# A change to a kernel

A Trainium2 kernel in raw Bass. Each change is traced through the code before it is run; then its result is given, and at the end why.

## The inputs

From the reference program:

~~~python
D_MODEL = 1024
BATCH = 1
SEQ = 256
DEPTH = 1
D_MIX = D_MODEL
HEAD_DIM = 64
D_RWKV = D_MIX // 2
D_NSA = D_MIX - D_RWKV
RWKV_HEADS = D_RWKV // HEAD_DIM
NSA_Q_HEADS = D_NSA // HEAD_DIM
NSA_KV_HEADS = 2
NSA_GROUP = NSA_Q_HEADS // NSA_KV_HEADS
D_KV = NSA_KV_HEADS * HEAD_DIM
LORA_W = 64
LORA_A = 64
LORA_G = 128
RWKV_SIZES = (D_RWKV, D_RWKV, D_RWKV, LORA_W, LORA_A, LORA_G)
N_RWKV_COLS = sum(RWKV_SIZES)
CMP_BLOCK = 32
CMP_STRIDE = 16
CMP_HIDDEN = 256
SEL_BLOCK = 64
SEL_TOPK = 16
WINDOW = 512
Q_BLOCK = 128
NSA_SIZES = (D_NSA, D_KV, D_KV, D_KV, D_KV, D_KV, D_KV, 3 * NSA_Q_HEADS)
N_NSA_COLS = sum(NSA_SIZES)
N_IN = N_RWKV_COLS + N_NSA_COLS
D_FF = -(-8 * D_MODEL // (3 * 256)) * 256
NORM_EPS = 1e-6
GN_EPS = 64e-5
NEG = -1e30
BIG = 1e30
DEPTH_2 = 2
EPS = 1e-6
BLOCK_Q = 128
D_FF_2 = 2816
GLA_HEADS = 4
GLA_DK = 64
GLA_DV = 128
GLA_GATE_RANK = 16
GLA_GATE_NORMALIZER = 16.0
GLA_CHUNK = 64
FOX_HEADS = 8
FOX_DH = 64
DSA_HEADS = 16
DSA_DH = 64
def setup_inputs(seed=0):
    out = dict(first_inputs(seed))
    for name, value in second_inputs(seed + 1).items():
        if name != "x":
            out[name + "_2"] = value
    return out
def setup_inputs(seed=0):
    import zlib
    import numpy as np
    out = dict(_drawn_inputs(seed))
    spreads = {}
    factors = {'rwkv_k_k': 2.725,
     'rwkv_lnx_w': 2.933,
     'rwkv_lnx_b': 4.095,
     'nsa_pe_k': 5.528,
     'gla_b_gate_2': 5.475,
     'gla_norm_g_2': 3.893,
     'mla_kv_norm_g_2': 8.0,
     'final_norm_g_2': 2.73}
    for name, (base, spread) in spreads.items():
        noise = np.random.default_rng([zlib.crc32(name.encode()), seed]).standard_normal(out[name].shape)
        drawn = base * np.exp(spread * noise) if base else spread * noise
        out[name] = __import__('jax').numpy.asarray(drawn.astype(out[name].dtype))
    for name, factor in factors.items():
        out[name] = (out[name] * factor).astype(out[name].dtype)
    return out
~~~

## The kernel

This version passes the check below. Parts that the changes do not touch are left out, as marked.

~~~python
from contextlib import ExitStack
import numpy as np
import concourse.bass as bass
from concourse import mybir
F32 = mybir.dt.float32
F32R = mybir.dt.float32r
U8 = mybir.dt.uint8
ALU = mybir.AluOpType
ACT = mybir.ActivationFunctionType
AX = mybir.AxisListType
P = 128
T, D = 256, 1024
TT, KC = T // P, D // P
F = 2816
FC = F // P
HD = 64
SLOT = 3 * 1024
RING = 4
NC_CMP, CMP_STRIDE = 15, 16
LEVELS = 7
DECAY = float(np.exp(-0.5))
# ... lines 22 to 25 left out
BASE = {}
NSLOTS = 0
for _name, _n in SLOTS:
    BASE[_name] = NSLOTS
# ... lines 30 to 38 left out
NCONST = 0
# ... lines 40 to 42 left out
MASKS = 512 + 2 * LEVELS * P
IN_ITEMS = ([("col", 0), ("col", 1)] + [("col", b) for b in range(2, 6)] + [("zw", j) for j in range(4)]
            + [("za", j) for j in range(4)] + [("g", j) for j in range(4)] + [("col", b) for b in range(6, 22)]
            + [("tok", 0), ("tok", 1), ("gate", 0)])
EVEN_ITEMS = ([("small", 0)] + [("col", b) for b in range(4)] + [("gz", 0), ("gz", 1)]
              + [("col", b) for b in range(4, 16)]
              + [("tok", t, n) for n in range(3) for t in range(TT)])
ODD_ITEMS = ([("ki", 0)] + [("ckv", t) for t in range(TT)] + [("small", t) for t in range(TT)]
             + [("qi", j) for j in range(4)] + [("q", j) for j in range(8)])
UKV_ITEMS = [("kh", j) for j in range(8)] + [("vh", t, n) for t in range(TT) for n in range(2)]
FIRST = COL["reverse"][0]
RWKV_UNITS = 16
QUADS = RWKV_UNITS // 4
def build(nc, x_in, wstream, gains, consts_in, masks_in, scratch, out):
    ctx = ExitStack()
    with ctx:
        at = {}
        def sb(name, shape, dt=F32):
            at[name] = nc.sbuf_base
            return ctx.enter_context(nc.sbuf_tensor(name, shape, dt))
        def over(name, shape, under, skip=0):
# ... lines 64 to 70 stand in the diff
                 "ynT_ps ynT_ev cmp_z cmp_h cmp_row cmp_hT cmp_hact cmp_kv cmp_ready gates_ready gates_ps gate_tok "
# ... lines 72 to 77 left out
        xn = sb("xn", [P, TT, D])
        uT = sb("uT", [P, KC, T])
        yT = sb("yT", [P, KC, T])
        gb = sb("gb", [P, 2, D])
        ring = sb("ring", [P, RING, SLOT])
        ffb = sb("ffb", [P, 4, T])
        cst = sb("cst", [P, NCONST])
        msk = sb("msk", [P, MASKS], U8)
        small = sb("small", [P, 256])
        WK = 20480
        wk = sb("wk", [P, WK])
        ps = [ctx.enter_context(nc.psum_tensor(f"ps{i}", [P, 512], F32)) for i in range(8)]
        def C(name, lo=0, hi=None):
            o, n = COL[name]
            return cst[:, o + lo:o + (n if hi is None else hi)]
        def W(off, *shape):
            n = int(np.prod(shape))
            a = wk[:, off:off + n]
            if len(shape) == 2:
                a = a.rearrange("p (a b) -> p a b", b=shape[1])
            if len(shape) == 3:
                a = a.rearrange("p (a b c) -> p a b c", b=shape[1], c=shape[2])
            return a
        ident = C("ident")
        w_gu = over("w_gu", [P, 2, 2, 2 * D], "wk")
# ... lines 103 to 110 stand in the diff
        sg = wk[:, 12 * D:12 * D + 2 * T].rearrange("p (a b) -> p a b", a=2)
        ss, rstd = small[:, 0:2], small[:, 2:4]
# ... lines 113 to 117 left out
        tmp = W(5120, 4, T)
# ... lines 119 to 122 left out
        E1, E2, E3, cs = W(10240, 4, T), W(11264, 4, T), W(12288, 4, T), W(13312, 4, T)
# ... lines 124 to 126 left out
        csp = W(16384, 4, T)
# ... lines 128 to 205 left out
        cT = W(14592, 2, T)
# ... lines 207 to 213 stand in the diff
            if it[0] == "tok" and it[1] == 1:
                USED["even"][n] = [[16, 17], [18, 19, 20], [21, 22, 23]][it[2]]
# ... lines 216 to 222 stand in the diff
        for k, items in (("in", IN_ITEMS), ("even", EVEN_ITEMS), ("odd", ODD_ITEMS), ("ukv", UKV_ITEMS)):
            IB[k] = n
            n += len(items)
        PIECES = [[(0, 1, 3, 7), None, (1, 1, 6, 4)], [(0, 1, 7, 7), None, (1, 1, 8, 4)],
                  [(0, 0, 9, 7), (0, 1, 10, 7), (1, 0, 11, 7), (1, 1, 12, 4)]]
# ... lines 228 to 245 stand in the diff
                for j in range(RING):
                    sp.wait_ge(s[f"free{j}"], r + 1)
                    sp.dma_start(ring[:, j, :],
                                 wstream[bass.ds(r * RING + (RING + j), 1)].rearrange("a p n -> p (a n)")
                                 ).then_inc(s[f"land{j}"], 16)
            for i in range(RING * (rounds + 1), NS):
# ... lines 252 to 258 stand in the diff
            return ring[:, i % RING, :]
        @block.tensor
        def _(pe):
            def land(i):
                pe.wait_ge(s[f"land{i % RING}"], 16 * (i // RING + 1))
            def mm(o, l, r, start=True, stop=True):
                return pe.matmul(o, l, r, start=start, stop=stop, skip_group_check=True)
# ... lines 266 to 282 stand in the diff
                    for k in range(KC):
# ... lines 284 to 331 left out
            def out_proj(o, b):
# ... lines 333 to 358 left out
                pe.sem_inc(s["op_acc"], 1)
            def item(q):
# ... lines 361 to 382 stand in the diff
                for k in range(KC):
                    for n, (a, b) in enumerate(PASSES):
                        last = mm(bank[:, 0:T], w[a][:, k, f:f + P], uT_r[b][:, k, :],
                                  k == 0 and n == 0, k == KC - 1 and n == 2)
                return last
            def tok_split(kind, bank, blk, t, lo, hi):
                w = parts(kind, blk)
                for k in range(KC):
                    for n, (a, b) in enumerate(PASSES):
                        last = mm(bank[:, 0:hi - lo], uT_r[b][:, k, t * P:(t + 1) * P], w[a][:, k, lo:hi],
                                  k == 0 and n == 0, k == KC - 1 and n == 2)
                return last
# ... lines 395 to 399 left out
            def freed(n, i):
                pe.wait_ge(s["item_ps"], n)
                pe.sem_inc(s[f"free{i % RING}"], 1)
            def w_in():
                b = BASE["w_in"]
                for n, it in enumerate(IN_ITEMS):
# ... lines 406 to 423 stand in the diff
                    if it == ("g", 3):
# ... lines 425 to 663 left out
            def odd_in():
# ... lines 665 to 704 left out
                for n, it in enumerate(UKV_ITEMS):
# ... lines 706 to 713 left out
                    else:
                        _, t, half = it
# ... lines 716 to 721 left out
                    last.then_inc(s["item_ps"], 1)
                    if it == ("kh", 7) or it == ("vh", 1, 1):
# ... lines 724 to 730 stand in the diff
            rwkv()
            attention("nsa", "cmp_ready", 2, {6: lambda: rwkv_T(0), 18: lambda: rwkv_T(1), 32: lambda: piece(0, 0)})
            out_proj(0, BASE["w_out"])
            norm_T(1)
            ffn(0)
            norm_T(3)
            ffn(1)
            norm_T(4)
            mm(ps[7][0:16, 0:384], C("t5")[0:32, :], C("t5_onehot")[0:32, :]).then_inc(s["t5_ps"], 1)
            pe.wait_ge(s["t5_sb"], 1)
            even_in()
            gla()
            tok_T(ogla, 2)
            attention("fox", "gla_ready", 2, {14: lambda: piece(1, 0)})
            out_proj(1, BASE["even_out"])
            norm_T(5)
            ffn(2)
            norm_T(6)
            ffn(3)
            norm_T(7)
            odd_in()
            attention("dsa", "item_ev", IB["ukv"] + len(UKV_ITEMS), {16: lambda: piece(2, 0), 24: lambda: piece(2, 1)})
            out_proj(2, BASE["odd_out"])
            norm_T(8)
            ffn(4)
        @block.scalar
        def _(act):
            cnt = {}
            ready = dict.fromkeys(names, 0)
            def A(ins, name="a_step", n=1):
                cnt[name] = cnt.get(name, 0) + n
                ins.then_inc(s[name], n)
# ... lines 763 to 789 stand in the diff
                        c0, t = 4 * (i % 2), i // 2
                        act.copy(uT_r[0][:, c0:c0 + 4, t * P:(t + 1) * P],
                                 ps[4 + i][:, :].rearrange("p (c n) -> p c n", c=4)).then_inc(s["uT_hi"], 1)
# ... lines 793 to 810 stand in the diff
                if q + c >= 2:
                    act.wait_ge(s["gu_ps"], r + (q + c - 1))
                act.copy(w_gu[:, c % 2, 0, :], slot(i)[:, 0:2 * D]).then_inc(s["hi_a"], 1)
            def hi_b(f, c, r=0):
# ... lines 815 to 838 left out
            def w_in():
                for n, it in enumerate(IN_ITEMS):
                    q = IB["in"] + n
                    act.wait_ge(s["item_ps"], q + 1)
                    bank = ps[4 + q % 4][:, 0:T]
                    name, j = it
                    if name == "col" and j < 14:
# ... lines 846 to 851 stand in the diff
# ... lines 852 to 874 left out
                    else:
                        A(act.copy(glT[0:24, :], bank[0:24, :]), "item_ev")
# ... lines 877 to 896 stand in the diff
# ... lines 897 to 1053 left out
            def odd_in():
                for n, it in enumerate(ODD_ITEMS):
# ... lines 1056 to 1060 left out
                    if it[0] == "q":
                        A(act.mul(oqT[:, j, :], bank, HD ** -0.5), "item_ev")
                        hi_after("odd", n)
                        for m in (2 * j, 2 * j + 1):
                            K = P * (m // 8 + 1)
# ... lines 1066 to 1088 left out
                for n, it in enumerate(UKV_ITEMS):
# ... lines 1090 to 1096 left out
                    else:
# ... lines 1098 to 1106 stand in the diff
            compress()
            rwkv()
            attention("nsa", {34: lambda: piece(0, 0)})
            out_proj(0, BASE["w_out"])
            norm(1)
            ffn(0)
            norm(2)
            norm(3)
            ffn(1)
            norm(4)
            act.wait_ge(s["t5_ps"], 1)
            A(act.copy(ffb[0:16, 0:2, :].rearrange("p a b -> p (a b)")[:, 0:384], ps[7][0:16, 0:384]), "t5_sb")
            act.dma_start(scratch, ffb[0:16, 0:2, :].rearrange("p a b -> p (a b)")[:, 0:384]).then_inc(s["t5_out"], 16)
            even_in()
            gla()
            attention("fox", {15: lambda: piece(1, 0)})
            out_proj(1, BASE["even_out"])
            act.wait_ge(s["t5_out"], 16)
            norm(5)
            ffn(2)
            norm(6)
            ffn(3)
            norm(7)
            act.dma_start(bias16, bass.AP(scratch.tensor, 0, [[1, P], [384, 16], [1, T]])).then_inc(s["t5_in"], 16)
            odd_in()
            attention("dsa", {18: lambda: piece(2, 0), 26: lambda: piece(2, 1)})
            out_proj(2, BASE["odd_out"])
            norm(8)
            ffn(4)
            norm(9)
        @block.gpsimd
        def _(gp):
            cnt = {}
            def G(ins, name="g_step"):
                cnt[name] = cnt.get(name, 0) + 1
                ins.then_inc(s[name], 1)
                gp.wait_ge(s[name], cnt[name])
            def rsqrt(o, i, scale, eps, name):
                n = i.shape[1]
                G(gp.tensor_scalar(o, i, scale, eps, ALU.mult, ALU.add))
                G(gp.tensor_tensor(o, o, C("neg_half", 0, n), ALU.pow), name)
# ... lines 1148 to 1161 stand in the diff
            gp.wait_ge(s["item_ps"], IB["in"] + len(IN_ITEMS))
            G(gp.memset(AA4[3], 0.0))
            gp.wait_ge(s["ab_ready"], 1)
            for k in range(3):
                G(gp.memset(AA4[k], 0.0), "id_ready")
            for t in range(TT):
                gp.wait_ge(s["var_ready"], t + 1)
                rsqrt(small[:, 96 + 8 * t:104 + 8 * t], small[:, 112 + 8 * t:120 + 8 * t], 1.0 / HD, 64e-5, "grs_ready")
            norm(1)
            norm(2)
            norm(3)
            norm(4)
            for k in fkT:
                G(gp.memset(k, 0.0), "pads_ready")
            gp.wait_ge(s["item_ps"], IB["even"] + len(EVEN_ITEMS))
            G(gp.memset(gA, 0.0), "id_ready")
            G(gp.memset(gS, 0.0), "id_ready")
            for t in range(TT):
                gp.wait_ge(s["var_ready"], 2 + t + 1)
                rsqrt(small[:, 128 + 4 * t:132 + 4 * t], small[:, 136 + 4 * t:140 + 4 * t], 1.0 / P, 1e-6, "grs_ready")
            norm(5)
            norm(6)
            norm(7)
            G(gp.memset(kiT, 0.0), "pads_ready")
            G(gp.memset(khT[0], 0.0), "pads_ready")
            gp.wait_ge(s["xT_ps"], 4 * TN[7] + 4)
            G(gp.memset(khT[1], 0.0), "pads_ready")
            gp.wait_ge(s["c_ss"], 2)
            rsqrt(small[:, 90:92], small[:, 88:90], 1.0 / 256, 1e-6, "c_rs")
            norm(8)
            norm(9)
        @block.vector
        def _(v):
            cnt = {}
            def V(ins, name="v_step"):
                cnt[name] = cnt.get(name, 0) + 1
                ins.then_inc(s[name], 1)
                v.wait_ge(s[name], cnt[name])
            def norm(n, dst=None):
# ... lines 1201 to 1220 stand in the diff
                        c0, t = 4 * (i % 2), i // 2
                        v.tensor_tensor(uT_r[1][:, c0:c0 + 4, t * P:(t + 1) * P],
                                        ps[4 + i][:, :].rearrange("p (c n) -> p c n", c=4),
                                        uT_r[0][:, c0:c0 + 4, t * P:(t + 1) * P].bitcast(F32),
                                        ALU.subtract).then_inc(s["uT_lo"], 1)
                if n == 4:
                    v.wait_ge(s["small_hi"], 1)
# ... lines 1228 to 1234 stand in the diff
                v.tensor_tensor(view(ring_r), view(ring), w_h[kind][blk // 3 % 2][:, :, f:f + P].bitcast(F32),
                                ALU.subtract).then_inc(s["lo_blk"], 1)
            def lo_a(f, c, r=0):
                q, i = FC * f, BASE[f"ffn{f}"] + c
                v.wait_ge(s["hi_a"], r + (q + c + 1))
                v.tensor_tensor(w_gu[:, c % 2, 1, :], slot(i)[:, 0:2 * D], w_gu[:, c % 2, 0, :].bitcast(F32),
                                ALU.subtract).then_inc(s["lo_a"], 1)
            def lo_b(f, c, r=0):
                q, i = FC * f, BASE[f"ffn{f}"] + c
                v.wait_ge(s["hi_b"], r + (q + c + 1))
                v.tensor_tensor(w_dn[:, c % 2, 1, :], slot(i)[:, 2 * D:3 * D], w_dn[:, c % 2, 0, :].bitcast(F32),
# ... lines 1246 to 1252 stand in the diff
                        xs = x[:, t, half * 512:(half + 1) * 512]
                        V(v.scalar_tensor_tensor(xs, ps[2 * t + half][:, :], scale, xs, ALU.mult, ALU.add),
                          "x_done" if half else "v_step")
            def ffn(f, scale):
# ... lines 1257 to 1261 left out
                    v.tensor_tensor(h, h, ps[4 + c % 2][:, T:2 * T], ALU.mult).then_inc(s["h_mul"], 1)
# ... lines 1263 to 1265 left out
                    v.tensor_copy(hr[:, 0, :], h).then_inc(s["h_hi"], 1)
                    v.wait_ge(s["h_hi"], r + (n + 1))
                    v.tensor_tensor(hr[:, 1, :], h, hr[:, 0, :].bitcast(F32), ALU.subtract).then_inc(s["h_ready"], 1)
# ... lines 1269 to 1276 left out
                with v.Fori(0, 4 * LOOPS, 4) as r:
                    for j in range(4):
# ... lines 1279 to 1285 stand in the diff
                dst = [lora[:, 0, :], lora[:, 1, :]] + [m[:, j, :] for m in (pk, pr, pv) for j in range(4)]
                def shift(js):
                    for j in js:
                        v.wait_ge(s["item_ev"], IB["in"] + order[j] + 1)
                        V(v.tensor_tensor(dst[j], raw[:, j % 4, 0:256], raw[:, j % 4, 1:257], ALU.subtract))
# ... lines 1291 to 1317 stand in the diff
                        V(v.tensor_tensor_scan(cs[:, c, tk], C("ones"), sgm[:, c, tk], 0.0, ALU.mult, ALU.add))
                V(v.tensor_tensor(csp, cs, sgm, ALU.subtract))
                mid = cs.rearrange("p c (t n) -> p (c t) n", t=2)
                V(v.tensor_scalar(small[:, 32:40], mid[:, :, 63], DECAY, None, ALU.mult))
# ... lines 1322 to 1328 stand in the diff
                    re = lambda a: a[:, c, :].rearrange("p (t n) -> p t n", t=2)
# ... lines 1330 to 1389 left out
                V(v.tensor_tensor(yT[:, 0:4, tk], yT[:, 0:4, tk], gg[:, :, tk], ALU.mult), "rwkv_ready")
# ... lines 1391 to 1395 left out
            def attention(kind, beside, before_last):
# ... lines 1397 to 1418 left out
                for i in range(n):
# ... lines 1420 to 1422 left out
                    K = a["K"]
# ... lines 1424 to 1432 left out
            def piece(o, j):
                v.wait_ge(s["y_hi"], Y0[o] + j + 1)
                if PIECES[o][j] is None:
                    ins = v.tensor_tensor(uT_r[1][:, 0:4, :], yT[:, 0:4, :], uT_r[0][:, 0:4, :].bitcast(F32),
                                          ALU.subtract)
                else:
                    t, half, _, bank = PIECES[o][j]
                    at_ = (slice(None), slice(4 * half, 4 * half + 4), slice(t * P, (t + 1) * P))
                    ins = v.tensor_tensor(uT_r[1][at_], ps[bank][:, :].rearrange("p (c n) -> p c n", c=4),
# ... lines 1442 to 1453 left out
            def out_proj(o, b):
                if o == 2:
                    piece(o, 2)
                w_lo(o, b, 2)
# ... lines 1458 to 1464 stand in the diff
                v.wait_ge(s["item_ev"], IB["even"] + EVEN_ITEMS.index(("gz", 1)) + 1)
# ... lines 1466 to 1476 left out
                for c in range(2):
                    for t in range(TT):
                        tk = slice(t * P, (t + 1) * P)
# ... lines 1480 to 1525 left out
            def odd_in():
# ... lines 1527 to 1532 left out
                for t in range(TT):
                    K = P * (t + 1)
                    for h in range(8):
# ... lines 1536 to 1542 left out
                        rl, sc = idxs[:, n % 2, 0:K], score[:, 0:K]
# ... lines 1544 to 1552 left out
                    V(v.tensor_scalar(sc, sc, -2e38, NEG, ALU.is_gt, ALU.mult))
                    V(v.tensor_tensor(selm[:, t, 0:K], sc, causal, ALU.add), "sel_ready")
            norm(0)
            w_in()
            rwkv()
            compress()
            attention("nsa", {8: lambda: rwkv_out(0), 20: lambda: rwkv_out(1), 35: lambda: piece(0, 0)},
                      lambda: first_parts(0, BASE["w_out"]))
            out_proj(0, BASE["w_out"])
            norm(1)
            ffn(0, 1.0)
            norm(2, x)
            norm(3)
            ffn(1, 0.5)
            norm(4)
            even_in()
            gla()
            attention("fox", {15: lambda: piece(1, 0)}, lambda: first_parts(1, BASE["even_out"]))
            out_proj(1, BASE["even_out"])
            norm(5)
            ffn(2, 0.5)
            norm(6)
            ffn(3, 0.5)
            norm(7)
            odd_in()
            attention("dsa", {19: lambda: piece(2, 0), 27: lambda: piece(2, 1)}, lambda: first_parts(2, BASE["odd_out"]))
            out_proj(2, BASE["odd_out"])
            norm(8)
            ffn(4, 0.5)
            norm(9, x)
def column_blocks(w, cols, width=3 * P):
# ... lines 1584 to 1601 left out
    w_in, od, ev = i["w_in"][0], i["odd_w_in_2"][0], i["even_w_in_2"][0]
# ... lines 1603 to 1629 left out
    wstream = np.stack(slots)
    assert wstream.shape == (NSLOTS, P, SLOT)
    gains = [i["norm1_g"][0], i["norm2_g"][0], i["norm_f_g"]] + [i["norm_g_2"][a, b] for a in range(2) for b in range(3)]
    gains = np.concatenate(gains + [i["final_norm_g_2"]])
    gains = np.ascontiguousarray(np.broadcast_to(gains, (P, gains.size)))
# ... lines 1635 to 1681 left out
    scratch = nc.dram_tensor("t5_row", (16, 384), F32, kind="Internal").ap()
# ... lines 1683 to 1686 left out
~~~

## The check

Each version is built for the chip and then run in the instruction-level simulator with its race detector on. The run must end, and the outputs must be finite and agree with the reference within bounds. A version can fail by a data race, a semaphore race, a deadlock, NaN or inf, wrong values, a read of memory that it has not written, or a refusal by the build. The simulator fills memory that was never written with NaN and refuses most reads of bytes that still belong to an earlier tile.

## Change 1, to the kernel above

~~~diff
--- before.py
+++ after.py
@@ -64,7 +64,7 @@
             return nc.alloc_sbuf_tensor_at(name, shape, F32R, offset=at[under] + 4 * skip)
         names = ("x0_loaded x1_loaded first_loaded consts_loaded masks_loaded masks_ready gain0 gain1 land0 land1 land2 land3 free0 free1 free2 free3 "
                  "a_step v_step g_step ss_ready rstd_ready xn_ready x_done xT_ps uT_a uT_v "
-                 "acc0_done gu_ps silu_ready h_mul h_hi h_ready gu_done down_done hi_a hi_b lo_a lo_b hi_blk lo_blk small_hi small_lo uT_hi uT_lo rwkv_ready y_hi y_lo wo_hi wo_lo op_chunk op_acc item_ps item_ev "
+                 "acc0_done gu_ps silu_ready h_mul h_hi h_ready gu_done down_done hi_a hi_b lo_a lo_b hi_blk lo_blk small_hi small_lo gate_hi gate_lo uT_hi uT_lo rwkv_ready y_hi y_lo wo_hi wo_lo op_chunk op_acc item_ps item_ev "
                  "shift_ready lora_in raw_free kk_sq n2_ps kk_clamped kk_sqrt kk_n2_read rk_ready bon_ps "
                  "bonus_read pads_ready eye_ready csm_ready e_ready scan_in ab_ready tok_ps tok_ev id_ready A_ps A_read "
                  "P_ps P_ev dM_ps M_ready rhs_ps rhs_ev sa_ps sa_ev y_ps s_ps y_ev s_ev var_ready grs_ready yn_ready "
@@ -103,8 +103,10 @@
         w_dn = over("w_dn", [P, 2, 2, D], "wk", 8 * D)
         h_r = over("h_r", [P, 2, 2, T], "ffb")
         ring_r = over("ring_r", [P, RING, SLOT], "ring")
-        w_h = {"even": [over(f"even_h{i}", [P, KC, 3 * P], "wk", o) for i, o in enumerate((9728, 17408))],
+        w_h = {"even": [over(f"even_h{i}", [P, KC, 3 * P], "wk", o) for i, o in enumerate((17408, 9728))],
+               "in": [over("in_h", [P, KC, 3 * P], "wk", 6144)] * 2,
                "odd": [over(f"odd_h{i}", [P, KC, 3 * P], "wk", o) for i, o in enumerate((4096, 9216))]}
+        w_gate = [over(f"gate_w{i}", [P, KC * 24], "wk", 9216 + KC * 24 * i) for i in range(2)]
         w_small = [over(f"even_small{i}", [P, KC * 40], "wk", 14336 + KC * 40 * i) for i in range(2)]
         wo_h = [over(f"out_h{i}", [P, SLOT], "wk", o) for i, o in enumerate((13312, 12800, 12288))]
         uT_r = [over("uT_h", [P, KC, T], "uT"), over("uT_l", [P, KC, T], "yT")]
@@ -207,7 +209,9 @@
         score = W(15104, T)
         bias16 = W(15360, 16, T)
         csc = W(7680, T)
-        USED = {"even": [[] for _ in EVEN_ITEMS], "odd": [[] for _ in ODD_ITEMS]}
+        USED = {"in": [{"col": [it[1]], "tok": [22, 23] if it[1] else []}.get(it[0], []) for it in IN_ITEMS],
+                "even": [[] for _ in EVEN_ITEMS], "odd": [[] for _ in ODD_ITEMS]}
+        LOOK = {"in": 3, "even": 6, "odd": 6}
         for n, it in enumerate(EVEN_ITEMS):
             if it[0] == "col":
                 USED["even"][n] = [it[1]]
@@ -216,7 +220,7 @@
         for n, it in enumerate(ODD_ITEMS):
             USED["odd"][n] = {"ki": [0], "ckv": [1, 2] if it[1] else [], "qi": [3 + it[1]], "q": [7 + it[1]]}.get(it[0], [])
         BLOCKS = {k: sum(len(b) for b in u) for k, u in USED.items()}
-        PB = {"even": 0, "odd": BLOCKS["even"]}
+        PB = {"in": 0, "even": BLOCKS["in"], "odd": BLOCKS["in"] + BLOCKS["even"]}
         UN = {k: att_units(k) for k in ("nsa", "fox", "dsa")}
         UB = {"nsa": 0, "fox": len(UN["nsa"]), "dsa": len(UN["nsa"]) + len(UN["fox"])}
         IB, n = {}, 0
@@ -228,18 +232,22 @@
         Y0, YT0 = [0, 3, 6], [0, 2, 4]
         MIX = [(onsa, 4), (ofox, 4), (odsa, 0)]
         TN = {n: i for i, n in enumerate([0, 1, 3, 4, 5, 6, 7, 8])}
-        SPLIT_OF = {n: i for i, n in enumerate([1, 3, 4, 5, 6, 7, 8])}
-        PROJ_OF = {4: "even", 7: "odd"}
+        SPLIT_OF = TN
+        PROJ_OF = {0: "in", 4: "even", 7: "odd"}
         FFN_OF = {1: 0, 3: 1, 5: 2, 6: 3, 8: 4}
+        AHEAD = {1: 1, 2: 3, 4: 4, 5: 5, 6: 6, 8: 8}
+        kind_slot = {"in": "w_in", "even": "even_in", "odd": "odd_in"}.get
         LOOPS = (FC - 6) // 4
         @block.sync
         def _(sp):
             for t in range(TT):
                 sp.dma_start(x[:, t, :], x_in[t * P:(t + 1) * P, :]).then_inc(s[f"x{t}_loaded"], 16)
             for i in range(RING):
+                sp.dma_start(ring[:, i, :], wstream[i]).then_inc(s[f"land{i}"], 16)
                 if i == 1:
-                    sp.wait_ge(s["consts_loaded"], 16)
-                sp.dma_start(ring[:, i, :], wstream[i]).then_inc(s[f"land{i}"], 16)
+                    sp.dma_start(cst[:, FIRST:NCONST], consts_in[:, FIRST:NCONST]).then_inc(s["consts_loaded"], 16)
+            sp.dma_start(W(10240, MASKS), masks_in).then_inc(s["masks_loaded"], 16)
+            sp.dma_start(gb[:, 1, :], gains[:, D:2 * D]).then_inc(s["gain1"], 16)
             NS = NSLOTS
             rounds = (NS - RING) // RING
             with sp.Fori(0, rounds) as r:
@@ -252,7 +260,7 @@
                 sp.wait_ge(s[f"free{i % RING}"], i // RING)
                 sp.dma_start(ring[:, i % RING, :], wstream[i]).then_inc(s[f"land{i % RING}"], 16)
             for t in range(TT):
-                sp.wait_ge(s["xn_ready"], 2 * 9 + t + 1)
+                sp.wait_ge(s["xn_ready"], 4 * 9 + 2 * t + 2)
                 sp.dma_start(out[t * P:(t + 1) * P, :], x[:, t, :]).then_inc(s["stored"], 16)
             sp.wait_ge(s["stored"], 16 * TT)
         def slot(i):
@@ -266,17 +274,13 @@
             def norm_T(n):
                 k = TN[n]
                 for t in range(TT):
-                    pe.wait_ge(s["xn_ready"], 2 * n + t + 1)
                     for half in range(2):
+                        pe.wait_ge(s["xn_ready"], 4 * n + 2 * t + half + 1)
                         for c in range(4):
                             last = pe.transpose(ps[4 + 2 * t + half][:, c * P:(c + 1) * P],
                                                 xn[:, t, (4 * half + c) * P:(4 * half + c + 1) * P], ident)
                         last.then_inc(s["xT_ps"], 1)
-                if n:
-                    pe.wait_ge(s["uT_lo"], 4 * (SPLIT_OF[n] + 1))
-                else:
-                    pe.wait_ge(s["uT_a"], 2)
-                    pe.wait_ge(s["uT_v"], 2)
+                pe.wait_ge(s["uT_lo"], 4 * (SPLIT_OF[n] + 1))
             PASSES = [(0, 0), (1, 0), (0, 1)]
             def gate_up(j):
                 for m in range(2):
@@ -361,22 +365,9 @@
                 if q >= 4:
                     pe.wait_ge(s["item_ev"], q - 3)
                 return ps[4 + q % 4]
-            def col_block(bank, b, blk):
-                i = b + blk // 3
-                if blk % 3 == 0:
-                    land(i)
-                w = slot(i).rearrange("p (k f) -> p k f", k=KC)
-                for k in range(KC):
-                    last = mm(bank[:, 0:T], w[:, k, (blk % 3) * P:(blk % 3 + 1) * P], uT[:, k, :], k == 0, k == KC - 1)
-                return last
-            def tok_block(bank, i, t, lo, hi):
-                w = slot(i).rearrange("p (k f) -> p k f", k=KC)
-                for k in range(KC):
-                    last = mm(bank[:, 0:hi - lo], uT[:, k, t * P:(t + 1) * P], w[:, k, lo:hi], k == 0, k == KC - 1)
-                return last
             def parts(kind, blk):
                 pe.wait_ge(s["lo_blk"], PB[kind] + blk + 1)
-                i = (BASE[kind + "_in"] + blk // 3) % RING
+                i = (BASE[kind_slot(kind)] + blk // 3) % RING
                 return w_h[kind][blk // 3 % 2], ring_r[:, i, :].rearrange("p (k f) -> p k f", k=KC)
             def col_split(kind, bank, blk):
                 w, f = parts(kind, blk), blk % 3 * P
@@ -406,18 +397,20 @@
                     q = IB["in"] + n
                     bank = item(q)
                     if it[0] == "col":
-                        last = col_block(bank, b, it[1])
+                        last = col_split("in", bank, it[1])
                     elif it[0] in ("zw", "za", "g"):
                         if it == ("zw", 0):
+                            pe.wait_ge(s["consts_loaded"], 16)
                             pe.wait_ge(s["lora_in"], 3)
                         src = {"zw": "w2", "za": "a2", "g": "g2"}[it[0]]
                         last = mm(bank[:, 0:T], C(src, it[1] * P, (it[1] + 1) * P), tg if it[0] == "g" else td)
                     elif it[0] == "tok":
-                        last = tok_block(bank, b + 7, it[1], P, 3 * P)
+                        last = tok_split("in", bank, 23, it[1], P, 3 * P)
                     else:
-                        w = C("gate_w").rearrange("p (k n) -> p k n", k=KC)
                         for k in range(KC):
-                            last = mm(bank[0:24, 0:T], w[:, k, :], uT[:, k, :], k == 0, k == KC - 1)
+                            for m, (a, p) in enumerate(PASSES):
+                                last = mm(bank[0:24, 0:T], w_gate[a][:, 24 * k:24 * k + 24], uT_r[p][:, k, :],
+                                          k == 0 and m == 0, k == KC - 1 and m == 2)
                     last.then_inc(s["item_ps"], 1)
                     if (it[0] == "col" and it[1] % 3 == 2) or it == ("tok", 1):
                         freed(q + 1, b + 7 if it[0] == "tok" else b + it[1] // 3)
@@ -724,7 +717,6 @@
                         freed(q + 1, b if it[0] == "kh" else b + 1)
             pe.wait_ge(s["first_loaded"], 16)
             norm_T(0)
-            pe.wait_ge(s["consts_loaded"], 16)
             w_in()
             compress()
             rwkv_tok()
@@ -763,27 +755,26 @@
                 act.wait_ge(s[name], cnt[name])
             def gain(n):
                 if n >= 2:
-                    act.wait_ge(s["xn_ready"], 2 * (n - 1))
+                    act.wait_ge(s["xn_ready"], 4 * (n - 1))
                 act.dma_start(gb[:, n % 2, :], gains[:, n * D:(n + 1) * D]).then_inc(s[f"gain{n % 2}"], 16)
             def norm(n):
+                if n in AHEAD:
+                    if AHEAD[n] == 4:
+                        hi_block("even", 0)
+                    else:
+                        hi_a(FFN_OF[AHEAD[n]], 0)
                 for t in range(TT):
                     if n:
                         act.wait_ge(s["x_done"], 2 * (n - 1) + t + 1)
                     else:
                         act.wait_ge(s[f"x{t}_loaded"], 16)
-                    A(act.activation(xn[:, t, :], x[:, t, :], ACT.Square, accum_out=ss[:, t:t + 1]), "ss_ready")
+                    A(act.activation(xn[:, t, :], x[:, t, :], ACT.Square, scale=D ** -0.5, accum_out=ss[:, t:t + 1]),
+                      "ss_ready")
                 if 1 <= n <= 8:
                     gain(n + 1)
-                if n == 0:
-                    for t in range(TT):
-                        act.wait_ge(s["xT_ps"], 2 * t + 1)
-                        A(act.copy(uT[:, 0:4, t * P:(t + 1) * P],
-                                   ps[4 + 2 * t][:, :].rearrange("p (c n) -> p c n", c=4)), "uT_a")
                 if n in SPLIT_OF:
                     k = TN[n]
-                    if n in FFN_OF:
-                        hi_a(FFN_OF[n], 0)
-                    else:
+                    if n in (0, 7):
                         hi_block(PROJ_OF[n], 0)
                     for i in range(4):
                         act.wait_ge(s["xT_ps"], 4 * k + i + 1)
@@ -793,18 +784,18 @@
                 if n == 4:
                     act.copy(w_small[0][:, :], C("even_small")).then_inc(s["small_hi"], 1)
                 if n in PROJ_OF:
-                    for blk in range(1, 6):
+                    for blk in range(1, LOOK[PROJ_OF[n]]):
                         hi_block(PROJ_OF[n], blk)
             def hi_block(kind, blk):
-                i = BASE[kind + "_in"] + blk // 3
+                i = BASE[kind_slot(kind)] + blk // 3
                 act.wait_ge(s[f"land{i % RING}"], 16 * (i // RING + 1))
                 f = blk % 3 * P
                 act.copy(w_h[kind][blk // 3 % 2][:, :, f:f + P],
                          slot(i).rearrange("p (k f) -> p k f", k=KC)[:, :, f:f + P]).then_inc(s["hi_blk"], 1)
             def hi_after(kind, n):
                 for blk in USED[kind][n]:
-                    if blk + 6 < BLOCKS[kind]:
-                        hi_block(kind, blk + 6)
+                    if blk + LOOK[kind] < BLOCKS[kind]:
+                        hi_block(kind, blk + LOOK[kind])
             def hi_a(f, c, r=0, rr=0):
                 q, i = FC * f, BASE[f"ffn{f}"] + c
                 act.wait_ge(s[f"land{i % RING}"], rr + 16 * (i // RING + 1))
@@ -846,6 +837,9 @@
                         if j >= 4:
                             act.wait_ge(s["raw_free"], j - 3)
                         A(act.copy(raw[:, j % 4, 1:257], bank), "item_ev")
+                        if j == 5:
+                            act.wait_ge(s["consts_loaded"], 16)
+                            act.copy(w_gate[0][:, :], C("gate_w")).then_inc(s["gate_hi"], 1)
                         if j == 1:
                             act.wait_ge(s["shift_ready"], 2)
                             A(act.activation(td[0:64, :], lora[0:64, 0, :], ACT.Tanh), "lora_in")
@@ -877,20 +871,23 @@
                     if it == ("col", 7):
                         act.wait_ge(s["kk_clamped"], 1)
                         A(act.activation(tmp, tmp, ACT.Sqrt), "kk_sqrt")
-                    if it == ("col", 14):
-                        decays()
-                        act.wait_ge(s["pads_ready"], 3)
+                    hi_after("in", n)
+                    if name == "col" and 14 <= j < 18:
+                        if j == 14:
+                            act.wait_ge(s["csm_ready"], 1)
+                            act.wait_ge(s["masks_ready"], 1)
+                            act.wait_ge(s["pads_ready"], 3)
+                        decays(j - 14)
                 A(act.activation(glT[0:24, :], glT[0:24, :], ACT.Sigmoid), "gates_ready")
-            def decays():
-                act.wait_ge(s["csm_ready"], 1)
-                for c in range(4):
-                    for t in range(TT):
-                        tk = slice(t * P, (t + 1) * P)
-                        i = 2 * c + t
-                        for o, src, sc, b0 in ((E1, cs, -DECAY, 32), (E2, cs, DECAY, 40), (E3, csp, -DECAY, 32)):
-                            act.activation(o[:, c, tk], src[:, c, tk], ACT.Exp, scale=sc,
-                                           bias=small[:, b0 + i:b0 + i + 1]).then_inc(s["e_ready"], 1)
-                act.activation(small[:, 48:52], small[:, 52:56], ACT.Exp, scale=-DECAY).then_inc(s["e_ready"], 1)
+            def decays(c):
+                for t in range(TT):
+                    tk = slice(t * P, (t + 1) * P)
+                    i = 2 * c + t
+                    for o, src, sc, b0 in ((E1, cs, -DECAY, 32), (E2, cs, DECAY, 40), (E3, csp, -DECAY, 32)):
+                        act.activation(o[:, c, tk], src[:, c, tk], ACT.Exp, scale=sc,
+                                       bias=small[:, b0 + i:b0 + i + 1]).then_inc(s["e_ready"], 1)
+                if c == 3:
+                    act.activation(small[:, 48:52], small[:, 52:56], ACT.Exp, scale=-DECAY).then_inc(s["e_ready"], 1)
             def rwkv():
                 dsts = [vtok[:, 0, :], vtok[:, 1, :], bktok[:, 0, :], bktok[:, 1, :]]
                 for n in range(2):
@@ -1098,9 +1095,6 @@
                         A(act.copy(vh[:, it[1], it[2] * 512:(it[2] + 1) * 512], bk[:, :]), "item_ev")
             act.dma_start(cst[:, 0:FIRST], consts_in[:, 0:FIRST]).then_inc(s["first_loaded"], 16)
             gain(0)
-            act.dma_start(cst[:, FIRST:NCONST], consts_in[:, FIRST:NCONST]).then_inc(s["consts_loaded"], 16)
-            act.dma_start(W(5120, MASKS), masks_in).then_inc(s["masks_loaded"], 16)
-            gain(1)
             act.wait_ge(s["first_loaded"], 16)
             norm(0)
             w_in()
@@ -1148,14 +1142,14 @@
             def norm(n):
                 for t in range(TT):
                     gp.wait_ge(s["ss_ready"], 2 * n + t + 1)
-                    rsqrt(rstd[:, t:t + 1], ss[:, t:t + 1], 1.0 / D, 1e-6, "rstd_ready")
+                    rsqrt(rstd[:, t:t + 1], ss[:, t:t + 1], 1.0, 1e-6, "rstd_ready")
             G(gp.memset(raw[:, :, 0:1], 0.0), "scan_in")
             G(gp.memset(zk[:, 2, :], 0.0), "scan_in")
             G(gp.memset(zv[:, 2, :], 0.0), "scan_in")
             gp.wait_ge(s["first_loaded"], 16)
             norm(0)
             gp.wait_ge(s["masks_loaded"], 16)
-            G(gp.tensor_copy(msk[:], W(5120, MASKS)), "masks_ready")
+            G(gp.tensor_copy(msk[:], W(10240, MASKS)), "masks_ready")
             for k in (ksT, kwT, kcT[:]):
                 G(gp.memset(k, 0.0), "pads_ready")
             G(gp.memset(Sst, 0.0))
@@ -1201,20 +1195,15 @@
                 v.wait_ge(s[f"gain{n % 2}"], 16 * (n // 2 + 1))
                 for t in range(TT):
                     v.wait_ge(s["rstd_ready"], 2 * n + t + 1)
-                    V(v.scalar_tensor_tensor((xn if dst is None else dst)[:, t, :], x[:, t, :], rstd[:, t:t + 1],
-                                             gb[:, n % 2, :], ALU.mult, ALU.mult), "xn_ready")
+                    for half in range(2):
+                        hs = slice(half * 512, (half + 1) * 512)
+                        V(v.scalar_tensor_tensor((xn if dst is None else dst)[:, t, hs], x[:, t, hs], rstd[:, t:t + 1],
+                                                 gb[:, n % 2, hs], ALU.mult, ALU.mult), "xn_ready")
                     if n == 2:
                         v.sem_inc(s["x_done"], 1)
-                if n == 0:
-                    for t in range(TT):
-                        v.wait_ge(s["xT_ps"], 2 * t + 2)
-                        V(v.tensor_copy(uT[:, 4:8, t * P:(t + 1) * P],
-                                        ps[5 + 2 * t][:, :].rearrange("p (c n) -> p c n", c=4)), "uT_v")
                 if n in SPLIT_OF:
                     f = SPLIT_OF[n]
-                    if n in FFN_OF:
-                        lo_a(FFN_OF[n], 0)
-                    else:
+                    if n in (0, 7):
                         lo_block(PROJ_OF[n], 0)
                     for i in range(4):
                         v.wait_ge(s["uT_hi"], 4 * f + i + 1)
@@ -1228,7 +1217,7 @@
                     v.tensor_tensor(w_small[1][:, :], C("even_small"), w_small[0][:, :].bitcast(F32),
                                     ALU.subtract).then_inc(s["small_lo"], 1)
             def lo_block(kind, blk):
-                i = (BASE[kind + "_in"] + blk // 3) % RING
+                i = (BASE[kind_slot(kind)] + blk // 3) % RING
                 v.wait_ge(s["hi_blk"], PB[kind] + blk + 1)
                 f = blk % 3 * P
                 view = lambda r: r[:, i, :].rearrange("p (k f) -> p k f", k=KC)[:, :, f:f + P]
@@ -1246,7 +1235,12 @@
                                 ALU.subtract).then_inc(s["lo_b"], 1)
                 v.wait_ge(s["lo_b"], r + (q + c + 1))
                 v.sem_inc(s[f"free{i % RING}"], 1)
-            def residual(scale, first, n, last, m):
+            def residual(scale, first, n, last, m, norm_next):
+                if norm_next in AHEAD:
+                    if AHEAD[norm_next] == 4:
+                        lo_block("even", 0)
+                    else:
+                        lo_a(FFN_OF[AHEAD[norm_next]], 0)
                 for t, (sem, k) in enumerate(((first, n), (last, m))):
                     v.wait_ge(s[sem], k)
                     for half in range(2):
@@ -1279,7 +1273,7 @@
                         step(2 + j, r)
                 for c in range(2 + 4 * LOOPS, FC):
                     step(c)
-                residual(scale, "acc0_done", f + 1, "down_done", q + FC)
+                residual(scale, "acc0_done", f + 1, "down_done", q + FC, (2, 4, 6, 7, 9)[f])
             def w_in():
                 v.wait_ge(s["scan_in"], 3)
                 order = {j: n for n, it in enumerate(IN_ITEMS) if it[0] == "col" for j in [it[1]]}
@@ -1291,27 +1285,46 @@
                         V(v.scalar_tensor_tensor(dst[j], dst[j], C("mu", j, j + 1), raw[:, j % 4, 1:257],
                                                  ALU.mult, ALU.add), "shift_ready")
                         v.sem_inc(s["raw_free"], 1)
-                shift(range(0, 6))
+                        if j == 10:
+                            v.wait_ge(s["gate_hi"], 1)
+                            v.tensor_tensor(w_gate[1][:, :], C("gate_w"), w_gate[0][:, :].bitcast(F32),
+                                            ALU.subtract).then_inc(s["gate_lo"], 1)
+                lo_block("in", 1)
+                lo_block("in", 2)
+                for j in range(6):
+                    shift([j])
+                    lo_block("in", j + 3)
                 for c in range(4):
                     V(v.tensor_scalar(kk[:, c, :], pk[:, c, :], C("k_k", c, c + 1), None, ALU.mult))
-                v.wait_ge(s["masks_ready"], 1)
                 V(v.tensor_tensor(tmp, kk, kk, ALU.mult), "kk_sq")
+                lo_block("in", 9)
                 v.wait_ge(s["n2_ps"], 1)
                 for c in range(2):
                     V(v.tensor_scalar(tmp[:, 2 * c:2 * c + 2, :], ps[c][:, :].rearrange("p (a b) -> p a b", a=2),
                                       1e-24, None, ALU.max), "kk_clamped" if c else "v_step")
-                shift(range(6, 8))
+                shift([6])
+                lo_block("in", 10)
+                shift([7])
                 v.wait_ge(s["kk_sqrt"], 1)
-                V(v.reciprocal(tmp, tmp))
+                for c in range(4):
+                    V(v.reciprocal(tmp[:, c, :], tmp[:, c, :]))
+                    if c == 1:
+                        lo_block("in", 11)
                 V(v.tensor_tensor(kk, kk, tmp, ALU.mult))
+                shift([8])
+                lo_block("in", 12)
                 for c in range(4):
                     V(v.tensor_scalar(tmp[:, c, :], agm[:, c, :], -1.0, C("k_a", c, c + 1), ALU.add, ALU.mult))
                 V(v.scalar_tensor_tensor(kp, tmp, 1.0, pk, ALU.add, ALU.mult))
-                shift(range(8, 10))
+                shift([9])
+                lo_block("in", 13)
                 for c in range(4):
                     V(v.scalar_tensor_tensor(tmp[:, c, :], pr[:, c, :], C("r_k", c, c + 1), kp[:, c, :],
                                              ALU.mult, ALU.mult), "rk_ready" if c == 3 else "v_step")
-                shift(range(10, 12))
+                shift([10])
+                lo_block("in", 14)
+                shift([11])
+                lo_block("in", 15)
                 for c in range(4):
                     for t in range(TT):
                         tk = slice(t * P, (t + 1) * P)
@@ -1322,7 +1335,12 @@
                 V(v.tensor_scalar(small[:, 40:48], mid[:, :, 63], -DECAY, None, ALU.mult))
                 V(v.tensor_tensor(small[:, 52:56], cs[:, :, 127], cs[:, :, 63], ALU.subtract))
                 V(v.tensor_tensor(small[:, 52:56], small[:, 52:56], cs[:, :, 191], ALU.add), "csm_ready")
-                shift(range(12, 14))
+                for j in range(12, 14):
+                    shift([j])
+                    lo_block("in", j + 4)
+                for blk in range(18, BLOCKS["in"]):
+                    lo_block("in", blk)
+                v.wait_ge(s["item_ps"], IB["in"] + len(IN_ITEMS))
                 v.wait_ge(s["e_ready"], 25)
                 arv = arT.rearrange("p c t (w n) -> p c t w n", w=2)
                 for c in range(4):
@@ -1458,7 +1476,7 @@
                 piece(o, len(PIECES[o]) - 1)
                 for c in range(3, KC):
                     w_lo(o, b, c)
-                residual(1.0, "op_acc", 2 * o + 1, "op_acc", 2 * o + 2)
+                residual(1.0, "op_acc", 2 * o + 1, "op_acc", 2 * o + 2, (1, 5, 8)[o])
             def even_in():
                 for blk in range(1, 10):
                     lo_block("even", blk)
~~~

### Trace

1. Hunks in order.
 - Names: `gate_hi`, `gate_lo` added.
 - Overlays: `even_h` offsets swapped; `in_h` at wk 6144, one buffer listed twice; `w_gate` at 9216 and 9408.
 - `USED`, `LOOK`, `PB` gain "in"; `SPLIT_OF = TN`; `AHEAD` is new.
 - SP: issues consts, masks (now `W(10240, MASKS)`) and gain 1; the `consts_loaded` wait between ring loads goes; output wait is `4 * 9 + 2 * t + 2`.
 - PE: `norm_T` per half; `w_in` uses split weights; gate uses `w_gate`; the consts wait moves to `("zw", 0)`.
 - ACT: `gain` count, `AHEAD` prefetch, Square scale, `hi_block("in")`, gate copy, `decays` per c.
 - Pool: rsqrt scale 1.0, masks source.
 - DVE: halves in `norm`, `residual` prefetch, `w_in` interleave, final `item_ps` wait.

2. `xn_ready` now rises 4 per norm. `norm_T(0)`, t=0, half 0 waits 1; t=1, half 1 waits 4; n=8, t=1, half 1 waits 36. SP's last wait is 36+2+2=40, all of norm 9. `gain(n)` runs in norm n-1 and waits 4(n-1), covering norms 0 to n-2, hence the last reader of that gb half. Norm 2 adds 4 as well, and `v.sem_inc(s["x_done"], 1)` follows two awaited `V` calls. Counts agree.

3. Norm 0 now splits: 4 `uT_hi`, 4 `uT_lo`, 4 `xT_ps`. TN gives 0→0, 1→1, 3→2, 8→7, so norm 1 waits `uT_lo` 8 after norm 0's 4. Could item 0 write ps[4] while the split reads it? PE waits `uT_lo` 4; DVE's subtract read each bank and itself waited `uT_hi`, so both readers are finished.

4. Block schedule for "in". BLOCKS = 22 columns + [22, 23] = 24. ACT makes blocks 0, 1, 2 in norm 0; item col j then makes j+3; col 19 makes 22 and col 20 makes 23. DVE's order is 0, 1, 2, 3 to 8, 9, 10, 11, 12, 13, 14, 15, 16, 17, 18 to 23: monotone and complete. Does hi_block(3) overwrite part 0 of `in_h` too early? ACT passed `item_ps` of col 0, and PE had waited `lo_blk` 1, so both PE and DVE have read it. Blocks 22 and 23 lie at columns 128 to 383 of slot 7, matching `tok_split(..., P, 3 * P)`.

5. Deadlock by hand.
 - Col 1: ACT waits `shift_ready` 2 before its hi_block(4); DVE does shift 1 before lo 4, and lo 3 needs only col 0.
 - lo 9 needs col 6, which needs `raw_free` 3 and lo 6; six shifts are done. `kk_sq` precedes lo 9, so PE can pass `("g", 3)`.
 - Col 7's `kk_clamped` comes before DVE asks for lo 10.
 - lo 15 needs col 12, hence `raw_free` 9; twelve shifts are done.
 - lo 17 needs col 14: `hi_after` precedes the `csm_ready` wait, and `csm_ready` itself precedes shift 12.
 - The new `item_ps` wait follows lo 23, the last thing PE needs from DVE on the printed lines.
 No cycle appears; lines 852 to 874 are left out.

6. Masks. MASKS = 512+14·128 = 2304, so wk 10240 to 12544, overlapping E1, E2 and part of E3. ACT waits `masks_ready` before `decays(0)`. DVE's dropped wait guarded `tmp` at 5120 to 6144, which masks no longer touch. DVE's later mask use follows `e_ready` 25, so it still follows `masks_ready`. `e_ready`: 4·2·3+1 = 25.

7. Constants. PE used to wait `consts_loaded` before all items. Now ACT waits at j == 5 before reading `gate_w`, and PE waits before zw. DVE's `k_k` read follows lo 8, which waits `hi_blk` 9; ACT posts that after its j == 5 wait. Shift 0 to 5 read `C("mu")` earlier. That is ordered only if mu lies before "reverse", in the first part: DVE inherits `first_loaded` through `rstd_ready`. The column table is left out, so this stays undecided.

8. `gate_lo` is incremented by DVE after shift 10, and no line waits on it. Does PE read `w_gate[1]` too soon? The gate item comes after both tok items, and `parts("in", 23)` waits `lo_blk` 24. Block 23's subtract is issued on DVE long after the gate subtract, with many awaited operations between. The Trainium skill's PSUM page calls the VectorE queue strict FIFO and says engine-attached increments fire on completion. Its Vector page says a held-back start is no visibility fence for an immediately following read, and names one intervening DVE operation as enough to remove that hazard; here there are dozens. `w_gate[0]` was waited for by DVE through `gate_hi`, so it is covered by the same chain. What remains open is whether the race detector credits completion order across different DVE semaphores. The printed slot release is similar: `lo_b` alone is awaited before `free` is raised, though `lo_a` read the same slot earlier.

9. Prefetch. ACT norm 1, 2, 5, 6, 8 call `hi_a` for ffn 0, 1, 2, 3, 4, and norm 4 calls `hi_block("even", 0)`. DVE's residuals pass 1, 5, 8 and 2, 4, 6, 7, 9, the same set. For ffn 1, q=22, c=0 waits `gu_ps` 21, so chunk 20, the last user of half 0, is over. `even_h0` at 17408 to 20480 clears w_gu (0 to 8192), w_dn (8192 to 12288) and sg (to 12800), which the swap makes possible. Which attention buffers share 0 to 4096 during out_proj is left out.

10. Values: Square with scale D^-0.5 sums to the mean, so rsqrt scale 1.0 plus 1e-6 is the same norm. The gate passes (0,0), (1,0), (0,1) match the other split matmuls, start only at k=0, m=0. gain1's first increment comes from SP; ACT's next on it follows norm 1's reads, ordered. F32R outputs and operand shapes mirror `w_small`.

11. Weighing: no certain fault on the printed lines. The riskiest new access is PE's read of `w_gate[1]` without `gate_lo`; `pe.wait_ge(s["lo_blk"], PB[kind] + blk + 1)` for block 23 closes it through DVE order. Second is mu before `consts_loaded`. If either is rejected, a data race comes first; the forecast is a pass.

Verdict before the run: it passes the check (chance of passing: 64 in 100).

### Result

The version passed the check.

## Why change 1 passed

A near version deadlocked:

~~~text
DeadlockException: Deadlock detected!
simulate(): machine quiescent with 48 timeline(s) still parked — deadlock:
  core 0 I-11867: parked on SemWait { wait: SyncWait { sync_type: semaphore, id: 113, ant_name: Some("free1"), wait_mode: sem_ge_reg, wait_value: None, wait_reg: Some("SP_tmp_82") }, receive_overhead_ns: 0 }
  core 0 I-256: parked on SemWait { wait: SyncWait { sync_type: semaphore, id: 139, ant_name: Some("lo_blk"), wait_mode: sem_ge_imm, wait_value: Some(5), wait_reg: None }, receive_overhead_ns: 29 }
~~~

From that version to this one (the hunks that bear on the fault; 17 others are left out):

~~~diff
--- before.py
+++ after.py
@@ -1334,6 +1293,6 @@
                 lo_block("in", 2)
                 for j in range(6):
+                    shift([j])
                     lo_block("in", j + 3)
-                    shift([j])
                 for c in range(4):
                     V(v.tensor_scalar(kk[:, c, :], pk[:, c, :], C("k_k", c, c + 1), None, ALU.mult))
~~~

The tightest spot is the start of DVE's `w_in`, where block splitting is interleaved with the token shifts. For `("col", 1)` ACT runs `act.wait_ge(s["shift_ready"], 2)` before `hi_after("in", n)`, and that `hi_after` makes block 4, the fifth `hi_blk`. DVE's `lo_block("in", 4)` waits `hi_blk` 5. The loop body `shift([j])` followed by `lo_block("in", j + 3)` raises `shift_ready` to 2 first, so ACT can go on.

The near version had those two lines the other way round. At j=1, DVE sat in `lo_block("in", 4)` waiting for `hi_blk` 5, while ACT waited for `shift_ready` 2, which only the `shift([1])` queued behind that wait could supply. PE, at column 4, waited in `parts` for `lo_blk` 4 + 1 = 5: exactly the parked `lo_blk`, value 5. Slot 1 is released only after column 5, so SP parked on `free1`, likely as a consequence. The message does not print the DVE and ACT waits.

The rule, from the code: an engine runs its stream in order, so a step that another engine needs must precede a wait on that engine's later work. Of the remaining `lo_block` waits in `w_in`, those for blocks 7 to 16 need a column (4 to 13) that ACT holds on `raw_free`, and the earlier shifts have already met each threshold. No chip run is shown.

The trace in hindsight. Step 5 decided it: "DVE does shift 1 before lo 4" is the very order whose reversal hung the near version. It skipped lo 11 to 14; recounted, these need columns 8 to 11, hence `raw_free` 5 to 8, and 8, 9, 10 and 11 shifts stand before them.

Step 9 is false in "the same set": `residual` receives eight values, while `AHEAD` has six keys; 7 and 9 are not in it and prefetch nothing.

Step 5's passage through `("g", 3)` and step 6's later mask use rest partly on left-out lines. The pass settles, for the simulator, step 7's `mu` doubt, step 8's question whether `lo_blk` covers the missing `gate_lo` wait, and step 9's question about out_proj buffers.

To carry over. When weight preparation is interleaved with a consumer's work on one engine, check for each wait in the new order which item its producer must finish, and whether that item needs a step placed after the wait. Here swapping two adjacent lines was enough to close a cycle.
